# A change to a kernel

A Trainium2 kernel in Tile. Each change is traced through the code before it is run; then its result is given, and at the end why.

## The inputs

From the reference program:

~~~python
D_MODEL = 1024
BATCH = 1
SEQ = 256
DEPTH = 1
PLE_DIM = 256
HEAD_DIM = 64
D_MIX = D_MODEL
SB_HEADS = D_MIX // 2 // HEAD_DIM
RET_HEADS = D_MIX // 2 // HEAD_DIM
SB_WIDTH = SB_HEADS * HEAD_DIM
RET_WIDTH = RET_HEADS * HEAD_DIM
D_IN = 3 * SB_WIDTH + 4 * RET_WIDTH
Q_BLOCK = 128
RET_CHUNK = 128
ROPE_BASE = 10000.0
N_EXPERTS = 32
TOP_K = 4
D_EXPERT = D_MODEL
SWIGLU_LIMIT = 7.0
SWIGLU_ALPHA = 1.702
MOE_BLOCK = 128
EPS = 1e-6
GRID_W = 64
N_Q_HEADS = 8
N_KV_HEADS = 2
Q_PER_KV = N_Q_HEADS // N_KV_HEADS
ATTN_WIDTH = N_Q_HEADS * HEAD_DIM
KV_WIDTH = N_KV_HEADS * HEAD_DIM
ROPE_THETA = 10000.0
AXIAL_DIM = HEAD_DIM // 2
SSD_D_INNER = D_MODEL
SSD_HEADDIM = 64
SSD_HEADS = SSD_D_INNER // SSD_HEADDIM
SSD_GROUPS = 2
SSD_HEADS_PER_GROUP = SSD_HEADS // SSD_GROUPS
SSD_STATE = 128
CONV_K = 5
CHUNK = 128
CONV_CH = SSD_D_INNER + 2 * SSD_GROUPS * SSD_STATE
N_BRANCH = 2
D_FF = ((8 * D_MODEL // 3 + 255) // 256) * 256
D_IN_PROJ = sum(IN_SPLITS)
def setup_inputs(seed=0):
    out = dict(first_inputs(seed))
    for name, value in second_inputs(seed + 1).items():
        if name != "x":
            out[name + "_2"] = value
    return out
def setup_inputs(seed=0):
    import zlib
    import numpy as np
    out = dict(_drawn_inputs(seed))
    spreads = {}
    factors = {'sb_q_gain': 2.984,
     'b_up_gate': 4.549,
     'b_down': 5.169,
     'g_ple_norm': 8.0,
     'q_norm_2': 8.0,
     'k_norm_2': 8.0,
     'conv_b_2': 2.752}
    for name, (base, spread) in spreads.items():
        noise = np.random.default_rng([zlib.crc32(name.encode()), seed]).standard_normal(out[name].shape)
        drawn = base * np.exp(spread * noise) if base else spread * noise
        out[name] = __import__('jax').numpy.asarray(drawn.astype(out[name].dtype))
    for name, factor in factors.items():
        out[name] = (out[name] * factor).astype(out[name].dtype)
    return out
~~~

## The kernel

This version passes the check below. Parts that the changes do not touch are left out, as marked.

~~~python
import math
from contextlib import ExitStack
import numpy as np
import concourse.bass as bass
import concourse.tile as tile
from concourse import mybir
from concourse.masks import make_identity
F32 = mybir.dt.float32
F32R = mybir.dt.float32r
I32 = mybir.dt.int32
AF = mybir.ActivationFunctionType
ALU = mybir.AluOpType
AX = mybir.AxisListType
PSUM = bass.MemoryType.PSUM
P = 128
D = 1024
T = 256
EPS = 1e-6
NEG = -1e30
SLOTS = 64
CAP = 64
G = 4
# ... lines 23 to 30 left out
RING3 = 5
CW, CB, GMIX, GFFN, GPLE, G1PRE, G2PRE, GSSD, GNG, GNB = 0, 60, 72, 80, 88, 96, 104, 112, 120, 124
def f32(ap):
    return ap.bitcast(F32)
def half(n):
    return slice(n * 512, n * 512 + 512)
def blk(b):
    return slice(b * P, b * P + P)
# ... lines 39 to 41 left out
def weave(steps, pieces, per=1):
# ... lines 43 to 61 left out
        return self.ts[self.i][i]
class Net:
    def __init__(self, tc, a, out, ctx):
        self.tc, self.nc, self.a, self.out, self.ctx = tc, tc.nc, a, out, ctx
        e = ctx.enter_context
        self.cp = e(tc.tile_pool(name="const", bufs=1))
        self.rings = [e(tc.tile_pool(name="ring", bufs=5))]
# ... lines 69 to 74 stand in the diff
        self.splits()
        self.sm = e(tc.tile_pool(name="small", bufs=2))
    def pool(self, es, name, bufs=1, **kw):
        return es.enter_context(self.tc.tile_pool(name=name, bufs=bufs, reuse_waits="tile", **kw))
    def splits(self):
        self.wsp = self.pool(self.right, "wsplit", 3, side="right")
    def raw(self):
        self.turn += 1
# ... lines 83 to 88 stand in the diff
    def oldest(self):
        last = [(i, p) for p in self.rings for i in [j for j, q in enumerate(self.used) if q is p][-5:]]
        return [(p, "raw") for _, p in sorted(last, key=lambda t: t[0])]
    def rows_of(self, w, n):
        raw = self.raw().rearrange("p a f -> p (a f)").rearrange("p (c f) -> p c f", c=n)
        self.nc.sync.dma_start(raw, w.rearrange("(c p) f -> p c f", p=P))
        return raw
    def chunk(self, parts):
        raw = self.raw()
        o = 0
        for w in parts:
            rows, n = w.shape
            self.nc.sync.dma_start(raw[:, :rows // P, o:o + n], w.rearrange("(c p) f -> p c f", p=P))
            o += n
        return raw
    def split(self, raw, c, n=512, kc=2):
        hi = self.wsp.tile([P, 2, 512], F32R, name="whi")
        lo = self.wsp.tile([P, 2, 512], F32R, name="wlo")
        self.hilo(hi[:, :kc, :n], lo[:, :kc, :n], raw[:, c:c + kc, :n])
        return hi, lo
    def hilo(self, hi, lo, src):
        a = self.nc.scalar.copy(hi, src)
        b = self.nc.vector.tensor_tensor(lo, src, f32(hi), op=ALU.subtract)
        self.last = (a.ins, b.ins)
# ... lines 113 to 121 left out
        for ins in self.pin:
            es.enter_context(self.tc.issue_after(ins))
        return self.r, (raws, units)
    def lin(self, xh, xl, w, pool, ps, k0=0, nk=None, tag="lin", done=None, pre=(), last=None):
# ... lines 126 to 132 left out
        for c0 in range(0, kn, 4):
            kc = min(4, kn - c0)
            raw = pre[0][c0 // 4] if pre and c0 // 4 < len(pre[0]) else self.chunk([w[c0 * P:(c0 + kc) * P]])
# ... lines 136 to 157 left out
    def lin_t(self, xh, xl, parts, pool, tag="lin", done=None, pre=()):
        nc = self.nc
        nk = parts[0].shape[0] // P
        ps = [pool.tile([P, 2, T], F32, name=f"pt_{tag}", tag=tag) for _ in range(2)]
        for c0 in range(0, nk, 4):
            raw = pre[0][c0 // 4] if pre and c0 // 4 < len(pre[0]) else self.chunk([w[c0 * P:c0 * P + 512] for w in parts])
            for c1 in (0, 2):
                hi, lo = pre[1].pop(0) if pre and pre[1] else self.split(raw, c1)
                for c in range(2):
                    k = c0 + c1 + c
                    for j in range(4):
                        o = ps[j // 2][:, j % 2, :]
                        cs = blk(j)
# ... lines 171 to 182 left out
        ps = [p.tile([P, 4, P], F32, name=f"tr_{t}", tag=t) for p, t in pools]
# ... lines 184 to 201 left out
        self.last, self.pin = (i.ins, j.ins), pin
# ... lines 203 to 206 left out
    def rstd(self, ss, n, dim, name="rs", dst=None):
# ... lines 208 to 210 left out
    def rms(self, x, dst=None, ss=None):
        nc = self.nc
        if ss is None:
            ss = self.squares(x, 0, self.sm.tile([P, 2, 2], F32, name="ss4"))
# ... lines 215 to 217 left out
        return self.rstd(s2, 2, D, dst=dst)
# ... lines 219 to 240 left out
    def start(self):
        nc, cp, a = self.nc, self.cp, self.a
        nc.scalar.preload_act_table_set("natural_log_exp_and_others")
        self.xt = cp.tile([P, 2, D], F32, name="xt")
# ... lines 245 to 256 left out
        self.ident = cp.tile([P, P], F32, name="ident")
# ... lines 258 to 264 left out
        self.junk = cp.tile([P, 512], F32, name="junk")
        self.gc = cp.tile([P, P], F32, name="gc")
        return g8
    def columns(self, g8, pool, tag):
        ps = pool.tile([P, 8], F32, name="pvec8", tag=tag)
        self.nc.tensor.transpose(ps, g8, self.ident[:8, :8])
        self.nc.vector.tensor_copy(self.gc[:, GMIX:GMIX + 8], ps)
    def small_loads(self, pool):
# ... lines 273 to 285 left out
        self.wr = cp.tile([P, 8, 32], F32, name="wr")
# ... lines 287 to 295 left out
    def dma_start(self, out, in_):
        self.later.append(lambda: self.nc.sync.dma_start(out, in_))
    def more_columns(self, pool, tag):
        ps = pool.tile([P, P], F32, name="pvec", tag=tag)
# ... lines 300 to 303 left out
        self.nc.gpsimd.tensor_tensor(self.wr, self.wr, g, op=ALU.mult)
# ... lines 305 to 309 left out
        nc.gpsimd.iota(pi, pattern=[[0, 1]], base=0, channel_multiplier=1)
# ... lines 311 to 348 left out
    def mixer(self, g8):
        nc, a, tc, xt = self.nc, self.a, self.tc, self.xt
        with ExitStack() as es:
            p1 = self.pool(es, "mixA")
            p2 = self.pool(es, "mixB", 2)
            pl = self.pool(es, "pslin", 4, space=PSUM)
# ... lines 355 to 357 left out
            xh = self.big.tile([P, 8, T], F32R, name="xh", tag="g0")
            xl = self.big.tile([P, 8, T], F32R, name="xl", tag="g1")
# ... lines 360 to 374 left out
            def rope_tables():
# ... lines 376 to 379 left out
                for n in ("ret_q", "ret_k"):
# ... lines 381 to 383 left out
                    for b in range(2):
                        for hf in range(2):
                            s = slice(hf * 32, hf * 32 + 32)
                            o = slice((1 - hf) * 32, (1 - hf) * 32 + 32)
# ... lines 388 to 401 left out
                nc.gpsimd.memset(bones, 0.0)
                for h in range(2):
                    nc.gpsimd.memset(bones[h * 64:h * 64 + 64, h * 64:h * 64 + 64], 1.0 / 64)
                K.update(bones=bones, ntri=ntri, nones=nones)
            def decays():
                dif_i = p2.tile([P, T], I32, name="dif_i", tag="gy2")
                nc.gpsimd.iota(dif_i, pattern=[[1, T]], base=0, channel_multiplier=-1)
# ... lines 409 to 415 stand in the diff
                K["dec"] = dec
            def group(col, done, **kw):
                return self.lin(xh, xl, w[:, half(col)], pl, [], done=done, **kw)
            def heads(rope_n, name, gc=None):
                q_ = []
                o = "qk".index(name[0]) * 4
                qT = turned["ab".index(name[1])][:, o:o + 4]
                def done(ps):
                    for b in range(2):
                        q = p2.tile([P, 8, 64], F32, name="hq", bufs=4)
                        nc.scalar.activation(q.rearrange("p h d -> p (h d)"), ps[b], AF.Copy, scale=r1[:, b:b + 1])
                        sq = p2.tile([P, 8, 64], F32, name="hsq")
                        nc.scalar.activation(sq.rearrange("p h d -> p (h d)"), ps[b], AF.Square, scale=r1[:, b:b + 1])
                        ss = self.sm.tile([P, 8], F32, name="hss")
                        nc.vector.tensor_reduce(ss, sq, AX.X, ALU.add)
                        r = self.rstd(ss, 8, 64, "h")
                        nc.vector.tensor_tensor(q, q, r.unsqueeze(2).to_broadcast([P, 8, 64]), op=ALU.mult)
                        if rope_n:
                            rc, rs = rope[rope_n]
                            sw = p2.tile([P, 8, 64], F32, name="hsq")
                            for hf in range(2):
                                s = slice(hf * 32, hf * 32 + 32)
                                o = slice((1 - hf) * 32, (1 - hf) * 32 + 32)
                                nc.vector.tensor_tensor(sw[:, :, s], q[:, :, o], rs[:, b, s].unsqueeze(1).to_broadcast([P, 8, 32]), op=ALU.mult)
                            nc.vector.tensor_tensor(q, q, rc[:, b, :].unsqueeze(1).to_broadcast([P, 8, 64]), op=ALU.mult)
                            nc.vector.tensor_tensor(q, q, sw, op=ALU.add)
                        q_.append(q)
                def turn():
                    for b in range(2):
                        pt = pm.tile([P, 4, P], F32, name="pt", tag="m")
                        for c in range(4):
                            nc.tensor.transpose(pt[:, c, :], q_[b][:, 2 * c:2 * c + 2, :].rearrange("p h d -> p (h d)"), self.ident)
                        if gc is not None:
                            nc.scalar.activation(qT[:, :, blk(b)], pt, AF.Copy, scale=gc())
# ... lines 450 to 457 stand in the diff
                        if centre:
                            h = v[:, b, :].rearrange("p (h d) -> p h d", d=64)
                            m = self.sm.tile([P, 8], F32, name="hss")
                            nc.vector.tensor_reduce(m, h, AX.X, ALU.add)
                            nc.vector.scalar_tensor_tensor(h, m.unsqueeze(2).to_broadcast([P, 8, 64]), -1.0 / 64, h, ALU.mult, ALU.add)
                return v, done
            def scores(kT, qT, h):
                hs = slice((h % 2) * 64, (h % 2) * 64 + 64)
                z = pm.tile([P, 512], F32, name="z", tag="m")
                nc.tensor.matmul(z[:, 0:256], kT[hs, h // 2, 0:P], qT[hs, h // 2, :], start=True, stop=True)
                nc.tensor.matmul(z[:, 256:384], kT[hs, h // 2, P:T], qT[hs, h // 2, P:T], start=False, stop=True, skip_group_check=True)
                return z
            def values(v, wt, h, py):
                o = slice((h % 2) * 64, (h % 2) * 64 + 64)
                nc.tensor.matmul(py[o, :], v[:, 0, h * 64:h * 64 + 64], wt[:, 0:256], start=True, stop=False)
# ... lines 473 to 482 stand in the diff
                    g = p2.tile([P, 512], F32, name="hq", bufs=4)
                    nc.scalar.activation(g, ps[b], AF.Copy, scale=r1[:, b:b + 1])
                    e = p2.tile([P, 512], F32, name="hsq")
                    nc.scalar.activation(e, g, AF.Abs)
                    nc.scalar.activation(e, e, AF.Exp, scale=-1.0)
                    nc.scalar.activation(e, e, AF.Ln, bias=1.0)
                    nc.vector.scalar_tensor_tensor(e, g, 0.0, e, ALU.min, ALU.subtract)
                    nc.scalar.activation(e, e, AF.Exp)
                    nc.vector.tensor_tensor(rg[:, b, :], g, e, op=ALU.mult)
            S = {}
# ... lines 493 to 495 left out
            def stick1(h):
# ... lines 497 to 499 left out
                nc.scalar.activation(sp, sp, AF.Exp, scale=-1.0)
# ... lines 501 to 504 left out
            def stick2(h):
# ... lines 506 to 510 left out
                wt = p2.tile([P, 384], F32, name="wt", bufs=4)
# ... lines 512 to 514 left out
            def stick3(h):
                if h % 2 == 0:
                    S["py"] = py_.tile([P, T], F32, name="py", tag="y")
# ... lines 518 to 526 left out
            def ret1(h):
                dec = K["dec"]
                z = scores(kb, qb, h)
                wt = p2.tile([P, 384], F32, name="wt", bufs=4)
# ... lines 531 to 535 left out
                    R["py", h // 2] = pm.tile([P, T], F32, name="py", tag="m")
# ... lines 537 to 548 left out
                nc.vector.tensor_tensor(y, R["py", c], R["y2", c], op=ALU.mult)
                nc.vector.tensor_scalar(y, y, self.gc[:, GNG + c:GNG + c + 1], self.gc[:, GNB + c:GNB + c + 1], ALU.mult, ALU.add)
                R["y", c] = y
            def gate_turn(i):
                pg = pl.tile([P, 2, T], F32, name="pg", tag="lin")
# ... lines 554 to 573 left out
            po = [[], []]
# ... lines 575 to 578 left out
            def add(n, ps):
                for b in range(2):
                    nc.vector.tensor_tensor(xt[:, b, half(n)], xt[:, b, half(n)], ps[b], op=ALU.add)
                if n == 0:
                    self.turn_half(0, pm, "m")
# ... lines 584 to 593 left out
            weave([group(0, qa_done, pre=pre), group(1, ka_done, pre=(self.raws, [])), group(2, va_done), group(3, qb_done), group(4, kb_done),
                   group(5, vb_done), group(6, rg_done), wout(0)], pieces, per=20)
            with ExitStack() as e1:
                for i, _ in enumerate(wout(1, add)):
                    if i == 1:
                        e1.enter_context(tc.issue_after(self.mm))
    def moe(self, stop=None):
        nc, a, tc, xt = self.nc, self.a, self.tc, self.xt
# ... lines 602 to 673 stand in the diff
                            nc.tensor.matmul(ps[j][q * 64:q * 64 + 64], xst[:, k, i], raw[:, half(2 * q + j)], start=k == 0, stop=k == 7, skip_group_check=True)
                u = b1.tile([P, 2, 512], F32, name="u")
                nc.scalar.copy(u[:, 0], ps[0])
                nc.vector.tensor_copy(u[:, 1], ps[1])
# ... lines 678 to 684 stand in the diff
                        nc.tensor.transpose(ph[:, c].rearrange("p q s -> p (q s)"), u[:, j, blk(c)], self.ident)
                    h = b2.tile([P, 4, 2, SLOTS], F32, name="h")
                    o = ex * 4 + j
                    nc.vector.tensor_tensor(h, ph, bT[:, :, o:o + 3:2].unsqueeze(3).to_broadcast([P, 4, 2, SLOTS]), op=ALU.add)
                    gl, li = h[:, :, 0], h[:, :, 1]
                    nc.vector.tensor_scalar(gl, gl, 7.0, None, ALU.min)
                    sg = b2.tile([P, 4, SLOTS], F32, name="sg")
                    nc.scalar.activation(sg, gl, AF.Sigmoid, scale=1.702)
                    nc.vector.tensor_scalar(li, li, 7.0, -7.0, ALU.min, ALU.max)
                    nc.vector.scalar_tensor_tensor(li, li, 1.0, gl, ALU.add, ALU.mult)
                    nc.vector.tensor_tensor(hT[:, 4 * j:4 * j + 4], sg, li, op=ALU.mult)
                H[ex] = hT
            def down(ex):
                hT = H.pop(ex)
                py = p_y.tile([P, 512], F32, name="py", tag="y")
                for k in range(8):
                    if k % 2 == 0:
                        raw = self.rows_of(a["w_down"][0, ex][k * P:k * P + 256], 2)
                    for n in range(2):
                        nc.tensor.matmul(py[n * 64:n * 64 + 64], hT[:, k], raw[:, k % 2, half(n)], start=k == 0, stop=k == 7, skip_group_check=True)
                if ex % 2 == 0:
                    Y[ex // 2] = b1.tile([P, 2, 512], F32, name="yy")
# ... lines 707 to 720 stand in the diff
                        pool, tag = (p_y, "y") if last and n else (p_m, "m")
                        po = pool.tile([P, 512], F32, name="po", tag=tag)
# ... lines 723 to 752 stand in the diff
                    if g + 1 < NG:
                        if i == 0:
                            select(g + 1)
# ... lines 756 to 768 stand in the diff
            self.right.close()
# ... lines 770 to 800 stand in the diff
            gm = b1.tile([P, 2, 32], F32, name="gm", tag="S0")
# ... lines 802 to 835 stand in the diff
                    nc.vector.tensor_tensor(ha[:, f], ha[:, f], v[0], op=ALU.mult)
                    nc.vector.tensor_scalar(v[1], v[1], -7.0, 1.0, ALU.max, ALU.add)
                    nc.vector.tensor_tensor(ha[:, f], ha[:, f], v[1], op=ALU.mult)
                for n in range(2):
# ... lines 840 to 869 stand in the diff
                nc.gpsimd.memset(iota[:, CAP:], -5.0)
            ustr = b2.tile([P, P], F32, name="ustr", tag="sg")
# ... lines 872 to 893 stand in the diff
            wide = lambda t: t.to_broadcast([P, 2, 32])
            for b in range(2):
                nc.vector.scalar_tensor_tensor(lg[:, b], pr[:, b], r[:, b:b + 1], self.brow, ALU.mult, ALU.add)
                nc.vector.max(m8[:, b], lg[:, b])
            nc.vector.tensor_tensor(eq, lg, wide(m8[:, :, 3:4]), op=ALU.is_equal)
            nc.vector.tensor_tensor(gt, lg, wide(m8[:, :, 3:4]), op=ALU.is_gt)
            flat = lambda t: t.rearrange("p b e -> p (b e)")
            nc.vector.tensor_tensor_scan(flat(cs), flat(keep), flat(eq), 0.0, ALU.mult, ALU.add)
# ... lines 902 to 917 stand in the diff
            for b in range(2):
                nc.scalar.activation(ex[:, b], lg[:, b], AF.Exp, bias=nm[:, b:b + 1])
            nc.vector.tensor_tensor(ex, ex, sel, op=ALU.mult)
# ... lines 921 to 932 stand in the diff
            nc.vector.tensor_reduce(mr, ps, AX.X, ALU.max)
            nc.vector.tensor_scalar(flag, mr, float(CAP + 1), None, ALU.is_ge)
        yield
# ... lines 936 to 943 stand in the diff
                gt = p2.tile([P, 512], F32, name="gt", tag="hT")
                s = xt[:, b, half(n)]
                nc.scalar.activation(gt, ps[b], AF.Sigmoid, scale=r[:, b:b + 1])
                nc.vector.tensor_tensor(gt, gt, self.pj[:, b, half(n)], op=ALU.mult)
                nc.vector.tensor_tensor(s, s, gt, op=ALU.add)
        with ExitStack() as es:
            r, pre = self.ahead_of(es, [w[:, half(0)]], lambda f: self.feat(xt, GPLE, xh, xl, pm, between=f),
                                   lambda: self.rms(xt, p1.tile([P, 2], F32, name="rple", tag="rple")))
            for n, (pool, tag) in enumerate(pw):
                run(self.lin(xh, xl, w[:, half(n)], pool, [], tag=tag, done=lambda ps, n=n: done(n, ps), pre=() if n else pre))
    def broadcast_rows(self, r, pool, p2, pm, name, tag="m"):
        nc = self.nc
        dg = p2.tile([P, 2, P], F32, name="diag", tag="t1", bufs=4)
        for b in range(2):
            nc.vector.tensor_scalar(dg[:, b], self.ident, r[:, b:b + 1], None, ALU.mult)
        ps = pm.tile([P, T], F32, name="prow", tag=tag)
# ... lines 960 to 962 left out
        nc.scalar.copy(R, ps)
# ... lines 964 to 968 left out
    def post_norm(self, grow, tiles):
        nc, xt = self.nc, self.xt
        ss = self.sm.tile([P, 2, 2], F32, name="ss4")
# ... lines 972 to 989 left out
    def mixer2(self):
        nc, a, tc, xt = self.nc, self.a, self.tc, self.xt
        with ExitStack() as es:
# ... lines 993 to 998 left out
            ident, ones = self.ident, self.ones
            K = {}
            xh = p1.tile([P, 8, T], F32R, name="xh", tag="xh")
            xl = p1.tile([P, 8, T], F32R, name="xl", tag="xl")
            ss = self.squares(xt, 0, self.sm.tile([P, 2, 2], F32, name="ss4"))
# ... lines 1004 to 1012 left out
            def constants():
# ... lines 1014 to 1023 left out
                at = p1.tile([64, 4, P], F32R, name="at")
# ... lines 1025 to 1032 left out
                sel = p1.tile([64, 16, 64], F32R, name="sel")
# ... lines 1034 to 1040 left out
            def rope_tables():
                for n in ("q", "k"):
# ... lines 1043 to 1045 left out
                    for b in range(2):
                        cs = self.cos[:, b, 32:64].rearrange("p (a f) -> p a f", a=2)
# ... lines 1048 to 1103 left out
            def dt_lin():
                ps = pw.tile([P, 512], F32, name="ps_dt", tag="lin")
                for c0 in (0, 4):
                    raw = self.chunk([w[c0 * P:c0 * P + 512, 3328:3360]])
# ... lines 1108 to 1170 left out
            Q = {}
# ... lines 1172 to 1183 left out
            def qk_heads(name, n, b):
                q, sq = Q[name, b]
                ss = self.sm.tile([P, n], F32, name=f"hs{n}")
# ... lines 1187 to 1212 left out
                        nc.tensor.transpose(pt[:, c, blk(b)], Q["k2", b][:, c].rearrange("p i d -> p (i d)"), ident)
                nc.scalar.copy(kT, pt)
            y = p1.tile([P, 8, T], F32, name="y")
            E, EB, ST = {}, {}, {}
# ... lines 1217 to 1228 left out
            def decay(h):
                gg = h // 8
                pr = pm.tile([P, 2, 2, P], F32, name="pr", tag="m")
# ... lines 1232 to 1246 left out
                    nc.tensor.matmul(pe, K["sel"][:, h:h + 2].rearrange("p i e -> p (i e)"),
                                     K["at"][:, 1:3].rearrange("p c l -> p (c l)"), start=True, stop=True)
# ... lines 1249 to 1254 left out
                py = py_.tile([P, 2, T], F32, name="py", tag="y")
# ... lines 1256 to 1268 left out
            def scores(h):
# ... lines 1270 to 1277 left out
                pr = p2.tile([P, 2, T], F32, name="prob", tag="E", bufs=4)
# ... lines 1279 to 1286 left out
            def probs(h):
                pr = Q.pop(("p", h))
# ... lines 1289 to 1292 left out
                pT = p2.tile([P, 2, T], F32, name="pT", tag="E", bufs=4)
                nc.scalar.copy(pT, pt)
                Q["pT", h] = pT
            def attend(h):
                i, c, kv = h % 2, h // 2, h // 4
                if i == 0:
                    Q["po"] = pm.tile([P, T], F32, name="pov", tag="m")
# ... lines 1300 to 1312 left out
            gates = p1.tile([P, 16, T], F32, name="gates")
# ... lines 1314 to 1321 left out
            Y = []
# ... lines 1323 to 1328 left out
                sg = p2.tile([P, T], F32, name="sg", tag="t1", bufs=4)
# ... lines 1330 to 1405 left out
    def ffn2(self, out=None):
        nc, a, xt = self.nc, self.a, self.xt
        F = 2816
        with ExitStack() as es:
# ... lines 1410 to 1413 left out
            xh = p1.tile([P, 8, T], F32R, name="xh")
            xl = p1.tile([P, 8, T], F32R, name="xl")
# ... lines 1416 to 1420 left out
            K = {}
# ... lines 1422 to 1441 left out
def program(tc, a, out, stop=None, start=None):
    with ExitStack() as ctx:
# ... lines 1444 to 1446 left out
        with tc.tile_pool(name="ring2", bufs=5) as ring2, tc.tile_pool(name="big", bufs=1) as big:
# ... lines 1448 to 1451 left out
            else:
                with tc.tile_pool(name="trig", bufs=1) as tp, tc.tile_pool(name="trigp", bufs=1, space=PSUM) as pp:
# ... lines 1454 to 1498 left out
~~~

## The check

Each version is built for the chip and then run in the instruction-level simulator with its race detector on. The run must end, and the outputs must be finite and agree with the reference within bounds. A version can fail by a data race, a semaphore race, a deadlock, NaN or inf, wrong values, a read of memory that it has not written, or a refusal by the build. The simulator fills memory that was never written with NaN and refuses most reads of bytes that still belong to an earlier tile. Tile gives a tile its slot at its first write; tiles of one tag take their slots in the order in which the code first writes them, while other ready work may be reordered; a deadlock over slots is found when the kernel is built.

## Change 1, to the kernel above

~~~diff
--- before.py
+++ after.py
@@ -69,6 +69,7 @@
         self.turn = 0
         self.order = []
         self.used = []
+        self.retire = None
         self.rT = self.ss = None
         self.later = []
         self.right = ctx.enter_context(ExitStack())
@@ -83,6 +84,8 @@
         for f in self.later[:6]:
             f()
         self.later = self.later[6:]
+        if self.retire and self.order[0][1] == "g0":
+            self.retire()
         pool, tag = self.order.pop(0) if self.order else (self.rings[self.turn % len(self.rings)], "raw")
         self.used.append(pool)
         return pool.tile([P, 4, 512], F32, name="raw", tag=tag)
@@ -409,7 +412,7 @@
                 dif = p2.tile([P, T], F32, name="dif", tag="gy", bufs=4)
                 nc.gpsimd.tensor_copy(dif, dif_i)
                 nc.gpsimd.affine_select(dif, dif, pattern=[[1, T]], compare_op=ALU.is_ge, fill=-NEG, base=0, channel_multiplier=-1)
-                dec = p1.tile([P, 8, T], F32, name="dec")
+                dec = self.big.tile([P, 8, T], F32, name="dec", tag="g4")
                 lg = np.log(np.float32(1.0) - np.float32(2.0) ** (np.float32(-5.0) - np.arange(8, dtype=np.float32)))
                 for h in range(8):
                     nc.scalar.activation(dec[:, h, :], dif, AF.Exp, scale=float(lg[h]))
@@ -450,8 +453,9 @@
                         else:
                             nc.scalar.copy(qT[:, :, blk(b)], pt)
                 return qT, done, turn
-            def plain(name, centre=False):
-                v = p1.tile([P, 2, 512], F32, name=f"v_{name}")
+            vs = self.big.tile([P, 2, 2, 512], F32, name="vs", tag="g5")
+            def plain(i, centre=False):
+                v = vs[:, i]
                 def done(ps):
                     for b in range(2):
                         nc.scalar.activation(v[:, b, :], ps[b], AF.Copy, scale=r1[:, b:b + 1])
@@ -473,10 +477,10 @@
                 nc.tensor.matmul(py[o, P:T], v[:, 1, h * 64:h * 64 + 64], wt[:, 256:384], start=False, stop=True)
             qa, qa_done, qa_turn = heads(None, "qa", lambda: K["gq8"])
             ka, ka_done, ka_turn = heads(None, "ka", lambda: self.gcol["sb_k"])
-            va, va_done = plain("va")
+            va, va_done = plain(0)
             qb, qb_done, qb_turn = heads("ret_q", "qb")
             kb, kb_done, kb_turn = heads("ret_k", "kb")
-            vb, vb_done = plain("vb", True)
+            vb, vb_done = plain(1, True)
             rg = p1.tile([P, 2, 512], F32, name="rg")
             def rg_done(ps):
                 for b in range(2):
@@ -602,72 +606,80 @@
         NG = 32 // G
         with ExitStack() as es:
             b1 = self.pool(es, "moe1")
-            hnh = b1.tile([P, 2, D], F32R, name="hnh")
-            hnl = b1.tile([P, 2, D], F32R, name="hnl")
+            hn = b1.tile([P, 2, D], F32, name="hn")
             gates = b1.tile([P, 2, 32], F32, name="gates")
             posm = b1.tile([P, 2, 32], F32, name="posm")
             iota = b1.tile([P, SLOTS], F32, name="iota")
             bT = b1.tile([P, 4, P], F32, name="bT")
             flag = b1.tile([1, 1], I32, name="flag")
-            gT = b1.tile([32, T], F32, name="gT")
-            b2 = self.pool(es, "moe2", 2)
+            gT = b1.tile([32, T], F32, name="gT", tag="cg2")
+            bd = b1.tile([32, D], F32, name="bd", tag="yy")
+            nc.scalar.dma_start(bd, a["b_down"][0])
+            b2 = self.pool(es, "moe2")
             p_up = self.pool(es, "psup", 2, space=PSUM)
             p_h = self.pool(es, "psh", 2, space=PSUM)
             p_y = self.pool(es, "psy", 2, space=PSUM)
             p_m = self.pool(es, "psm", 2, space=PSUM)
             self.right.close()
             ring3 = self.pool(self.right, "ring3", RING3, side="right")
-            self.order = (self.oldest() + [(self.big, f"g{i}") for i in range(3)] + [(ring3, "raw")] * RING3) * 40
+            old, g = self.oldest(), [(self.big, f"g{i}") for i in range(6)]
+            self.order = (old[:5] + [g[2]] + old[5:7] + [g[0], g[1], g[4]] + old[7:8] + [g[5]] + old[8:] + [(ring3, "raw")] * RING3) * 40
             route = self.route(b1, b2, p_h, p_y, p_m, gates, gT, posm, iota, bT, flag)
-            r, chosen = next(route)
             S, SG, XST, CG, Y, H, U = {}, {}, {}, {}, {}, {}, {}
+            extra = []
             def select(g):
                 es_ = slice(g * G, g * G + G)
-                S[g] = [b1.tile([P, G, SLOTS], F32R, name=f"S{b}") for b in range(2)]
+                S[g] = [b1.tile([P, G, SLOTS], F32, name=f"S{b}") for b in range(2)]
                 SG[g] = [b1.tile([P, G, SLOTS], F32, name=f"SG{b}") for b in range(2)]
                 XST[g] = (self.big if g % 2 else b1).tile([P, 8, G, SLOTS], F32, name="xst", tag="g3" if g % 2 else "xst")
                 for b in range(2):
-                    i = nc.vector.tensor_tensor(S[g][b], iota.unsqueeze(1).to_broadcast([P, G, SLOTS]),
+                    nc.vector.tensor_tensor(S[g][b], iota.unsqueeze(1).to_broadcast([P, G, SLOTS]),
                                             posm[:, b, es_].unsqueeze(2).to_broadcast([P, G, SLOTS]), op=ALU.is_equal)
-                return i.ins
             def select_gates(g):
                 es_ = slice(g * G, g * G + G)
                 for b in range(2):
-                    nc.gpsimd.tensor_tensor(SG[g][b], f32(S[g][b]),
+                    nc.gpsimd.tensor_tensor(SG[g][b], S[g][b],
                                             gates[:, b, es_].unsqueeze(2).to_broadcast([P, G, SLOTS]), op=ALU.mult)
-            def gather(g, k2):
-                ps = p_m.tile([P, 2, G, SLOTS], F32, name="pg", tag="m")
+            def gather(g, k2, first=False):
+                flat = lambda t: t.rearrange("p e s -> p (e s)")
+                ps = None if first else p_m.tile([P, 2, G, SLOTS], F32, name="pg", tag="m")
                 for kk in range(2):
-                    for b in range(2):
-                        for i, src in enumerate((hnh, hnl)):
-                            nc.tensor.matmul(ps[:, kk].rearrange("p e s -> p (e s)"), src[:, b, blk(2 * k2 + kk)], S[g][b].rearrange("p e s -> p (e s)"),
-                                             start=kk == 0 and b == 0 and i == 0, stop=b == 1 and i == 1, skip_group_check=True)
-                x, gain = XST[g][:, 2 * k2:2 * k2 + 2], self.gc[:, GFFN + 2 * k2:GFFN + 2 * k2 + 2]
-                flat = lambda t: t.rearrange("p k e s -> p k (e s)")
-                if k2 % 2:
-                    i = nc.vector.tensor_tensor(flat(x), flat(ps), gain.unsqueeze(2).to_broadcast([P, 2, G * SLOTS]), op=ALU.mult)
+                    k = 2 * k2 + kk
+                    o = p_m.tile([P, G, SLOTS], F32, name="pg1", tag="m") if first else ps[:, kk]
+                    for b in range(2):
+                        nc.tensor.matmul(flat(o), hn[:, b, blk(k)], flat(S[g][b]), start=b == 0 and (first or kk == 0), stop=b == 1, skip_group_check=True)
+                    if first:
+                        turn_out(g, k, o, kk)
+                if not first:
+                    if k2 % 2:
+                        gain = self.gc[:, GFFN + 2 * k2:GFFN + 2 * k2 + 2].unsqueeze(2).to_broadcast([P, 2, G * SLOTS])
+                        nc.vector.tensor_tensor(XST[g][:, 2 * k2:2 * k2 + 2].rearrange("p k e s -> p k (e s)"), ps.rearrange("p k e s -> p k (e s)"), gain, op=ALU.mult)
+                    else:
+                        for kk in range(2):
+                            turn_out(g, 2 * k2 + kk, ps[:, kk], 0)
+            def turn_out(g, k, o, on):
+                x, gain = XST[g][:, k], self.gc[:, GFFN + k:GFFN + k + 1]
+                if on:
+                    nc.vector.tensor_scalar(x, o, gain, None, ALU.mult)
                 else:
-                    for kk in range(2):
-                        i = nc.scalar.activation(flat(x)[:, kk], flat(ps)[:, kk], AF.Copy, scale=gain[:, kk:kk + 1])
-                return i.ins
+                    nc.scalar.activation(x, o, AF.Copy, scale=gain)
             def combine_weights(g):
                 for i in range(0, G, 2):
                     ps = p_m.tile([P, T], F32, name="pcg", tag="m")
                     for b in range(2):
                         nc.tensor.transpose(ps[:, blk(b)], SG[g][b][:, i:i + 2].rearrange("p e s -> p (e s)"), self.ident)
-                    cg = b1.tile([P, T], F32, name=f"cg{g % 2}{i}")
+                    cg = b1.tile([P, T], F32, name=f"cg{i}")
                     nc.scalar.copy(cg, ps)
                     CG[(g * G + i) // 2] = cg
-            def normed(k2):
-                cs = slice(k2 * 256, k2 * 256 + 256)
-                for b in range(2):
-                    i = nc.scalar.activation(hnh[:, b, cs], xt[:, b, cs], AF.Copy, scale=r[:, b:b + 1])
-                    nc.vector.scalar_tensor_tensor(hnl[:, b, cs], xt[:, b, cs], r[:, b:b + 1], f32(hnh[:, b, cs]), ALU.mult, ALU.subtract)
-                return i.ins
-            def up(ex):
+            def normed(n):
+                nc.scalar.activation(hn[:, 0, half(n)], xt[:, 0, half(n)], AF.Copy, scale=r[:, 0:1])
+                nc.gpsimd.tensor_scalar(hn[:, 1, half(n)], xt[:, 1, half(n)], r[:, 1:2], 0.0, ALU.mult, ALU.add)
+            def up(ex, ahead=None):
                 xst, i = XST[ex // G], ex % G
                 ps = [p_up.tile([P, 512], F32, name="pu") for _ in range(2)]
                 for k in range(8):
+                    if ahead:
+                        ahead(k)
                     raw = self.rows_of(a["w_up_gate"][0, ex][blk(k)], 1)[:, 0]
                     for j in range(2):
                         for q in range(2):
@@ -678,7 +690,7 @@
                 U[ex] = u
             def act(ex):
                 u = U.pop(ex)
-                hT = b2.tile([P, 8, SLOTS], F32, name="hT")
+                hT = b1.tile([P, 8, SLOTS], F32, name="hT31", tag="xst") if ex == 31 else b2.tile([P, 8, SLOTS], F32, name="hT")
                 for j in range(2):
                     ph = p_h.tile([P, 4, 2, SLOTS], F32, name="ph")
                     for c in range(4):
@@ -707,14 +719,13 @@
                 y = Y[ex // 2][ex % 2 * 64:ex % 2 * 64 + 64]
                 nc.scalar.copy(y[:, 0], py[0:64])
                 nc.vector.tensor_copy(y[:, 1], py[64:128])
-            def down_bias(n):
-                bd = b2.tile([P, 512], F32, name="bd", tag="h")[0:32]
-                nc.scalar.dma_start(bd, a["b_down"][0][:, half(n)])
-                for b in range(2):
-                    po = p_m.tile([P, 512], F32, name="pbd", tag="m")
-                    nc.tensor.matmul(po, gT[:, blk(b)], bd, start=True, stop=True)
-                    s = xt[:, b, half(n)]
-                    nc.vector.tensor_tensor(s, s, po, op=ALU.add)
+            def down_bias():
+                for n in range(2):
+                    for b in range(2):
+                        po = p_m.tile([P, 512], F32, name="pbd", tag="m")
+                        nc.tensor.matmul(po, gT[:, blk(b)], bd[:, half(n)], start=True, stop=True)
+                        s = xt[:, b, half(n)]
+                        nc.vector.tensor_tensor(s, s, po, op=ALU.add)
             def combine(c, last=False):
                 for n in range(2):
                     for b in range(2):
@@ -723,30 +734,31 @@
                         nc.tensor.matmul(po, CG[c][:, blk(b)], Y[c][:, n], start=True, stop=True)
                         s = xt[:, b, half(n)]
                         nc.vector.tensor_tensor(s, s, po, op=ALU.add)
-            normed(0)
-            last = select(0)
-            with tc.issue_after(last):
-                for k2 in range(4):
-                    if k2 > 0:
-                        normed(k2)
-                    i = gather(0, k2)
-                    if k2 == 1:
-                        last = i
-            with tc.issue_after(last):
+            with tc.manual_schedule(engines={mybir.EngineType.PE, mybir.EngineType.SP}):
+                r = next(route)
+                for n in range(2):
+                    normed(n)
+                select(0)
+                gather(0, 0, True)
                 next(route)
                 select_gates(0)
-            extra = self.ple_proj(b1, p_m)
-            with tc.manual_schedule(engines={mybir.EngineType.PE, mybir.EngineType.SP}):
-                for ex in range(32):
+                up(0, lambda k: gather(0, k // 2 + 1, True) if k in (0, 2, 4) else None)
+                next(route)
+                act(0)
+                down_bias()
+                combine_weights(0)
+                select(1)
+                gather(1, 0)
+                for ex in range(1, 29):
                     g, i = ex // G, ex % G
+                    if ex == 20:
+                        self.retire = lambda: extra.append(self.ple_proj(p_m))
                     up(ex)
-                    if ex == 31:
-                        act(ex)
-                        break
-                    if ex > 0:
-                        down(ex - 1)
+                    if extra:
+                        next(extra[0], None)
+                    down(ex - 1)
                     act(ex)
-                    if ex % 2 == 0 and ex > 0:
+                    if ex % 2 == 0:
                         combine(ex // 2 - 1)
                     if i == 0:
                         combine_weights(g)
@@ -756,13 +768,19 @@
                         gather(g + 1, i)
                         if i == 3:
                             select_gates(g + 1)
-                    else:
-                        next(extra)
-                    if ex in (4, 5):
-                        down_bias(ex - 4)
-            self.more_tokens(flag, posm, gates, hnh, hnl, b1, b2, p_up, p_m)
+                    if extra:
+                        next(extra[0], None)
+            self.more_tokens(flag, posm, gates, hn, b1, b2, p_up, p_m)
             with tc.manual_schedule(engines={mybir.EngineType.PE, mybir.EngineType.SP}):
-                down(30)
+                for ex in range(29, 32):
+                    up(ex)
+                    if ex == 31:
+                        act(ex)
+                    down(ex - 1)
+                    if ex < 31:
+                        act(ex)
+                    if ex == 30:
+                        combine(14)
                 down(31)
                 combine(15, True)
             self.order = []
@@ -770,31 +788,31 @@
             self.splits()
             if stop != "B":
                 self.ple((b1, b2, ((p_y, "y"), (p_up, "pu")), p_m))
-    def ple_proj(self, b1, p_m):
+    def ple_proj(self, p_m):
         nc, a = self.nc, self.a
-        p = [b1.tile([P, 256], F32, name=f"p{b}", tag=f"S{b}") for b in range(2)]
-        for b in range(2):
-            nc.scalar.dma_start(p[b], a["p"][0, 0][blk(b)])
+        self.retire = None
+        self.pj = self.big.tile([P, 2, D], F32, name="pj", tag="g0")
+        p = self.big.tile([P, 4, 512], F32, name="p", tag="g1")
+        p, pT = (p[:, i].rearrange("p (b d) -> p b d", b=2) for i in range(2))
+        self.order = [o for o in self.order if o[1] not in ("g0", "g1", "g5")]
+        nc.sync.dma_start(p, a["p"][0, 0].rearrange("(b p) d -> p b d", p=P))
         raw = self.rows_of(a["w_ple_proj"][0], 2)
-        yield
-        ps = p_m.tile([P, 2, T], F32, name="ppt", tag="m")
-        for b in range(2):
-            for c in range(2):
-                nc.tensor.transpose(ps[:, c, blk(b)], p[b][:, blk(c)], self.ident)
-        pT = [b1.tile([P, T], F32, name=f"pT{c}", tag=f"SG{c}") for c in range(2)]
-        for c in range(2):
-            nc.scalar.copy(pT[c], ps[:, c])
-        yield
-        self.pj = self.big.tile([P, 2, D], F32, name="pj", tag="g0")
-        self.order = [o for o in self.order if o[1] != "g0"]
-        for n in range(2):
+        def steps():
+            ps = p_m.tile([P, 2, T], F32, name="ppt", tag="m")
             for b in range(2):
-                ps = p_m.tile([P, 512], F32, name="ppj", tag="m")
                 for c in range(2):
-                    nc.tensor.matmul(ps, pT[c][:, blk(b)], raw[:, c, half(n)], start=c == 0, stop=c == 1)
-                nc.scalar.copy(self.pj[:, b, half(n)], ps)
-        yield
-    def more_tokens(self, flag, posm, gates, hnh, hnl, b1, b2, p_up, p_m):
+                    nc.tensor.transpose(ps[:, c, blk(b)], p[:, b, blk(c)], self.ident)
+            nc.scalar.copy(pT, ps)
+            yield
+            for n in range(2):
+                for b in range(2):
+                    ps = p_m.tile([P, 512], F32, name="ppj", tag="m")
+                    for c in range(2):
+                        nc.tensor.matmul(ps, pT[:, c, blk(b)], raw[:, c, half(n)], start=c == 0, stop=c == 1)
+                    nc.scalar.copy(self.pj[:, b, half(n)], ps)
+            yield
+        return steps()
+    def more_tokens(self, flag, posm, gates, hn, b1, b2, p_up, p_m):
         nc, a, tc, xt = self.nc, self.a, self.tc, self.xt
         more = nc.values_load(flag[0:1, 0:1], min_val=0, max_val=1)
         with tc.If(more > 0):
@@ -802,34 +820,31 @@
             nc.vector.scalar_tensor_tensor(gm, posm, float(CAP + 1), gates, ALU.is_ge, ALU.mult)
             gd = tc.dram_tile([P, 2, 32], F32, name="gd")
             nc.sync.dma_start(gd, gm)
-            xT = self.big.tile([P, 8, T], F32, name="xT", tag="g3")
+            xT = self.big.tile([P, 8, T], F32, name="xT", tag="g1")
+            ha = b1.tile([P, 8, T], F32, name="ha", tag="xst")
             for b in range(2):
                 for c0 in (0, 4):
-                    cs = slice(c0 * P, c0 * P + 512)
-                    t = b2.tile([P, 512], F32, name="xsum", tag="h")
-                    nc.vector.tensor_tensor(t, f32(hnh[:, b, cs]), f32(hnl[:, b, cs]), op=ALU.add)
                     ps = p_m.tile([P, 4, P], F32, name="pxt", tag="m")
                     for c in range(4):
-                        nc.tensor.transpose(ps[:, c], t[:, blk(c)], self.ident)
+                        nc.tensor.transpose(ps[:, c], hn[:, b, blk(c0 + c)], self.ident)
                     gain = self.gc[:, GFFN + c0:GFFN + c0 + 4].unsqueeze(2).to_broadcast([P, 4, P])
                     nc.vector.tensor_tensor(xT[:, c0:c0 + 4, blk(b)], ps, gain, op=ALU.mult)
-            ha = b1.tile([P, 8, T], F32, name="ha", tag="xst")
             with tc.For_i(0, 32, 1) as ev:
-                gc = b1.tile([P, 2], F32, name="gcx", tag="S1")
+                gc = b1.tile([P, 2], F32, name="gcx", tag="rff")
                 nc.sync.dma_start(gc, gd[:, :, bass.ds(ev, 1)].rearrange("p b o -> p (b o)"), allow_slow_non_contiguous=True)
-                bc = b1.tile([P, 16], F32, name="bc", tag="SG0")
+                bc = b1.tile([P, 16], F32, name="bc", tag="iota")
                 nc.sync.dma_start(bc, a["b_up_gate"][0][bass.ds(ev, 1)].rearrange("o (c p) -> p (o c)", p=P), allow_slow_non_contiguous=True)
                 wu = a["w_up_gate"][0][bass.ds(ev, 1)].rearrange("o (c p) f -> p (o c) f", p=P)
                 wd = a["w_down"][0][bass.ds(ev, 1)].rearrange("o (c p) f -> p (o c) f", p=P)
                 for f in range(8):
                     v = []
                     for i in range(2):
-                        wt = b1.tile([P, 8, P], F32, name="wtf", tag="u")
+                        wt = self.big.tile([P, 8, P], F32, name="wtf", tag="g5")
                         nc.sync.dma_start(wt, wu[:, :, blk(8 * i + f)])
                         ps = p_up.tile([P, T], F32, name="pf", tag="pu")
                         for k in range(8):
                             nc.tensor.matmul(ps, wt[:, k], xT[:, k], start=k == 0, stop=k == 7)
-                        t = b2.tile([P, T], F32, name="hf", tag="h")
+                        t = b1.tile([P, T], F32, name="hf", tag=("S1", "SG1")[i])
                         nc.vector.tensor_scalar(t, ps, bc[:, 8 * i + f:8 * i + f + 1], 7.0, ALU.add, ALU.min)
                         v.append(t)
                     nc.scalar.activation(ha[:, f], v[0], AF.Sigmoid, scale=1.702)
@@ -840,30 +855,32 @@
                     pb = [p_m.tile([P, 512], F32, name="pfd", tag="m") for _ in range(2)]
                     for k in range(8):
                         if k % 2 == 0:
-                            wt = b1.tile([P, 2, 512], F32, name="wdf", tag="yy")
+                            wt = self.big.tile([P, 2, 512], F32, name="wdf", tag="g5")
                             nc.sync.dma_start(wt, wd[:, k:k + 2, half(n)])
                         for b in range(2):
                             nc.tensor.matmul(pb[b], ha[:, k, blk(b)], wt[:, k % 2], start=k == 0, stop=k == 7)
                     for b in range(2):
                         nc.vector.scalar_tensor_tensor(xt[:, b, half(n)], pb[b], gc[:, b:b + 1], xt[:, b, half(n)], ALU.mult, ALU.add)
     def turn_half(self, n, pool, tag):
-        nc, xt = self.nc, self.xt
         if n == 0:
             self.rT = self.big.tile([P, 8, T], F32, name="rT", tag="g3")
             self.ss = self.sm.tile([P, 2, 2], F32, name="ss4")
         for b in range(2):
-            ps = pool.tile([P, 4, P], F32, name="ptr", tag=tag)
-            for c in range(4):
-                nc.tensor.transpose(ps[:, c, :], xt[:, b, blk(4 * n + c)], self.ident)
-            nc.vector.tensor_copy(self.rT[:, 4 * n:4 * n + 4, blk(b)], ps)
-            nc.scalar.activation(self.junk, xt[:, b, half(n)], AF.Square, accum_out=self.ss[:, b, n:n + 1])
+            self.turn_quarter(n, b, pool, tag)
+    def turn_quarter(self, n, b, pool, tag):
+        nc, xt = self.nc, self.xt
+        nc.scalar.activation(self.junk, xt[:, b, half(n)], AF.Square, accum_out=self.ss[:, b, n:n + 1])
+        ps = pool.tile([P, 4, P], F32, name="ptr", tag=tag)
+        for c in range(4):
+            nc.tensor.transpose(ps[:, c, :], xt[:, b, blk(4 * n + c)], self.ident)
+        nc.vector.tensor_copy(self.rT[:, 4 * n:4 * n + 4, blk(b)], ps)
     def route(self, b1, b2, p_h, p_y, p_m, gates, gT, posm, iota, bT, flag):
         nc, a, tc, xt = self.nc, self.a, self.tc, self.xt
         with ExitStack() as es:
             pl = self.pool(es, "route")
             braw = b2.tile([P, 512], F32, name="braw", tag="hT")
             nc.scalar.dma_start(braw, a["b_up_gate"][0].rearrange("e (q f) -> (e q) f", f=512))
-            io_i = b2.tile([P, SLOTS], I32, name="io_i", tag="sg")
+            io_i = b1.tile([P, SLOTS], I32, name="io_i", tag="S0")
             nc.gpsimd.iota(io_i, pattern=[[1, SLOTS]], base=1, channel_multiplier=0)
             nc.gpsimd.tensor_copy(iota, io_i)
             if CAP < SLOTS:
@@ -872,22 +889,29 @@
             nc.gpsimd.affine_select(ustr, self.ones, pattern=[[1, P]], compare_op=ALU.is_gt, fill=0.0, base=0, channel_multiplier=-1)
             wide6 = b2.tile([P, 8, 2, 32], F32, name="wide6", tag="h")
             keep, lg, gt, eq, cs, sel = (wide6[:, i] for i in range(6))
+            id4 = wide6[:, 6, 0]
             nc.gpsimd.memset(keep, 1.0)
             nc.gpsimd.memset(keep[:, 1, 0:1], 0.0)
+            nc.vector.tensor_reduce(id4, self.ident.rearrange("p (j e) -> p e j", j=4), AX.X, ALU.add)
+            if self.rT is None:
+                self.turn_half(0, p_y, "y")
             rT, ss = self.rT, self.ss
-            if rT is None:
-                self.turn_half(0, p_y, "y")
-                rT, ss = self.rT, self.ss
-            pr = p_h.tile([P, 2, 32], F32, name="pr", tag="ph")
+            p4 = p_h.tile([P, T], F32, name="p4", tag="ph")
             for n in range(2):
                 if n == 1:
-                    self.turn_half(1, p_m, "m")
-                for b in range(2):
-                    for k in range(4 * n, 4 * n + 4):
-                        nc.tensor.matmul(pr[:, b], rT[:, k, blk(b)], self.wr[:, k], start=k == 0 and b == 0, stop=k == 7, skip_group_check=True)
+                    for b in range(2):
+                        self.turn_quarter(1, b, p_m, "m")
+                for j in range(4):
+                    k = 4 * n + j
+                    nc.tensor.matmul(p4[j * 32:j * 32 + 32], self.wr[:, k], rT[:, k], start=n == 0, stop=n == 1, skip_group_check=True)
             s2 = self.sm.tile([P, 2], F32, name="ss2")
             nc.vector.tensor_tensor(s2, ss[:, :, 0], ss[:, :, 1], op=ALU.add)
             r = self.rstd(s2, 2, D, dst=b1.tile([P, 2], F32, name="rff"))
+            l4 = b1.tile([P, T], F32, name="l4", tag="SG0")
+            nc.vector.tensor_copy(l4, p4)
+            pr = p_h.tile([P, 2, 32], F32, name="pr", tag="ph")
+            for b in range(2):
+                nc.tensor.matmul(pr[:, b], l4[:, blk(b)], id4, start=b == 0, stop=True, skip_group_check=True)
             ex = gt
             m8 = pl.tile([P, 2, 8], F32, name="m8")
             cg = pl.tile([P, 2], F32, name="cgt")
@@ -902,16 +926,12 @@
             nc.vector.tensor_reduce(cg, gt, AX.X, ALU.add)
             nc.vector.tensor_tensor(cs, cs, wide(cg.unsqueeze(2)), op=ALU.add)
             nc.vector.scalar_tensor_tensor(eq, cs, 4.0, eq, ALU.is_le, ALU.mult)
-            chosen = nc.vector.tensor_tensor(sel, eq, gt, op=ALU.add).ins
+            nc.vector.tensor_tensor(sel, eq, gt, op=ALU.add)
             pp = p_m.tile([P, 2, 32], F32, name="pp", tag="m")
             nc.tensor.matmul(flat(pp), ustr, flat(sel), start=True, stop=True)
             nc.tensor.matmul(pp[:, 1], self.ones, sel[:, 0], start=False, stop=True, skip_group_check=True)
             nc.vector.scalar_tensor_tensor(posm, pp, 1.0, sel, ALU.add, ALU.mult)
-            yield r, chosen
-            pb = p_y.tile([P, 4, P], F32, name="pb", tag="y")
-            for c in range(4):
-                nc.tensor.transpose(pb[:, c], braw[:, blk(c)], self.ident)
-            nc.scalar.copy(bT, pb)
+            yield r
             nm = pl.tile([P, 2], F32, name="nm")
             sm = pl.tile([P, 2], F32, name="smx")
             nc.vector.tensor_scalar(nm, m8[:, :, 0], -1.0, None, ALU.mult)
@@ -921,12 +941,17 @@
             nc.vector.tensor_reduce(sm, ex, AX.X, ALU.add)
             nc.vector.reciprocal(sm, sm)
             nc.vector.tensor_tensor(gates, ex, wide(sm.unsqueeze(2)), op=ALU.mult)
+            m = pl.tile([P, 1], F32, name="om")
+            nc.vector.tensor_reduce(m, posm, AX.XY, ALU.max)
+            yield
+            pb = p_y.tile([P, 4, P], F32, name="pb", tag="y")
+            for c in range(4):
+                nc.tensor.transpose(pb[:, c], braw[:, blk(c)], self.ident)
+            nc.scalar.copy(bT, pb)
             pgt = p_m.tile([32, T], F32, name="pgt", tag="m")
             for b in range(2):
                 nc.tensor.transpose(pgt[:, blk(b)], gates[:, b], self.ident)
             nc.scalar.copy(gT, pgt)
-            m = pl.tile([P, 1], F32, name="om")
-            nc.vector.tensor_reduce(m, posm, AX.XY, ALU.max)
             ps = p_m.tile([1, P], F32, name="pom", tag="m")
             nc.tensor.transpose(ps, m, self.ident)
             mr = pl.tile([1, 1], F32, name="omr")
@@ -936,8 +961,8 @@
     def ple(self, pools):
         nc, a, xt = self.nc, self.a, self.xt
         p1, p2, pw, pm = pools
-        xh = self.big.tile([P, 8, T], F32R, name="plexh", tag="g1")
-        xl = self.big.tile([P, 8, T], F32R, name="plexl", tag="g2")
+        xh = self.big.tile([P, 8, T], F32R, name="plexh", tag="g2")
+        xl = self.big.tile([P, 8, T], F32R, name="plexl", tag="g4")
         w = a["w_ple_gate"][0]
         def done(n, ps):
             for b in range(2):
~~~

### Trace

1. The hunks, in order.
   - `self.retire` is added, and `raw()` calls it when `order[0]` has tag g0.
   - `dec` moves to big/g4. `va`/`vb` become halves of `vs` in big/g5.
   - In `moe`, fp32 `hn` replaces `hnh`/`hnl`. `gT` takes tag cg2, `bd` takes yy, and `b2` drops to one buffer. The slot order, `S` dtype, `gather`, `cg` tags and `normed` change.
   - `hT31` takes tag xst. `down_bias` is whole. The expert loop is 0, 1..28, then 29..31 after `more_tokens`.
   - `ple_proj` uses g0, g1 and one ring tile. `more_tokens` uses g1, g5, xst, rff, iota, S1, SG1.
   - `route` computes logits by four column tiles (`p4`, `l4`, `id4`). `plexh`/`plexl` go to g2/g4.

2. Space. `dec` is 8*256*4 = 8192 bytes and `vs` is 2*2*512*4 = 8192, the same as the two `[P,2,512]` tiles of 4096 each. In the mixer the sum is unchanged. In `moe`, big gains 16384.
   - `hnh`+`hnl` (16384) become `hn` (8192): -8192.
   - The cg tags go from four to two: -2048. `gT` shares cg2: -1024.
   - `b2` loses one copy each of hT 2048, h 2048, sg 1024: -5120.
   - The sum is -16384, so growth is zero. `bd` is 1024*4 = 4096, exactly `yy`. `l4` is 1024, exactly SG0. `io_i` is 256 in S0. Other phases cannot be totalled, as their lines are left out.

3. Router values. `id4[p,e]` sums `ident[p, 32j+e]` over j, giving 1 where p%32 == e. It is `wide6[:, 6, 0]`, shape [128,32], outside indices 0..5. `p4[j*32:j*32+32]` receives k=j at n=0 with start, and k=4+j at n=1 without.
   Does one start clear another group's bits? The Trainium skill's PSUM page makes the zero region bank × written quadrants, and each j owns one quadrant, so no. Output starts 0/32/64/96 are legal column tiles. Then `pr[:, b]` = l4.T @ id4 adds the four quadrants. With b=1 start is false and its columns' bits are clear, so it overwrites. The result is the full sum over eight k.

4. First gather. With `first`, each k has its own `p_m` tile, start at b=0, stop at b=1. Without it, `ps[:, kk]` starts only at kk=0,b=0; kk=1 lies in other columns of that bank, with cleared bits. Fp32 `hn` against fp32 0/1 `S` replaces the high-plus-low pair without losing value.
   Does `up(0)` read ahead of its data? Chunks 0,1 come from `gather(0, 0, True)`. `ahead(0)` makes 2,3, `ahead(2)` makes 4,5, `ahead(4)` makes 6,7. The read of `xst[:, k, i]` at k=2, 4 and 6 follows the write each time. PE is in code order and p_m's two slots are drained by ACT and DVE, which need nothing later from PE.

5. The GpSimd `tensor_scalar` in `normed` has SBUF operands only and computes xt*r+0. `down_bias` changes `xt` later, so `hn` holds the unbiased input by Tile's write-after-read wait.

6. `route` is a generator with three yields, and three `next` calls occur. `pl` opens at the first and closes before the third yield; no printed pool opens between.

7. Single slots at the start.
   - hT: `braw` is last read by `pb` transposes in stage three; `act(0)` follows.
   - h: `wide6` is last used by stage two's `ex`; `act(0)` follows.
   - S0: `io_i` is read by `tensor_copy(iota, io_i)` before `select(0)`.
   - SG0: `l4` is read by the `pr` matmuls before `select_gates(0)`.
   - cg2: `gT` is read in `down_bias()` before `combine_weights(0)` writes the i=2 tile.
   - yy: `bd` is read there too, before `down(0)` at ex=1 writes Y[0].
   - g3: `rT` is last read in route stage one; XST[1] is first written in `gather(1, 0)`.

8. Loop trips.
   - ex=1: up(1), down(0) frees hT, act(1) takes it; gather(1,1).
   - ex=3: gather(1,3), select_gates(1). SG[0] was read by combine_weights(0).
   - ex=4: down(3), act(4), combine(1) reads CG[1] in cg2, then combine_weights(1) rewrites cg0/cg2, then select(2).
   - ex=28: combine(13), combine_weights(7), with no further select.
   Could one cg slot per tag cycle? CG[2g-1] is read by `combine(ex // 2 - 1)` before the rewrite each time, so it does not.

9. `retire`, set at ex=20. With both rings giving ten `old` entries, the cycle is 10+5+5 = 20 raws and an expert uses 8+4 = 12, so g0 heads the list well before ex=28 ends. `ple_proj` clears `self.retire` before its own `rows_of`, so there is no recursion. It filters g0, g1, g5; the next entry is g4, which holds `w_ple_proj`.
   Does a later ring DMA need g4 before its readers? The cycle is then 17. If retire fires early in `down`, step one runs at that trip's end and step two after eight more raws, at most about 12 in all. If in `up`, both run within that trip. PE therefore reaches the readers before SP's next g4.
   In `p, pT = (...)` the generator is exhausted before either name is bound, so both views come from the tile. The p DMA fills row 0, `nc.scalar.copy(pT, ps)` fills row 1 before the matmuls, and shapes are [128,2,256] throughout.

10. `more_tokens` after ex=28.
    - xT in g1: p/pT are done. wt in g5: filtered out of the order, with old reads issued.
    - ha in xst: XST[6] was last read by up(27).
    - gcx in rff: `r` was last read by `normed`. bc in iota: last read by select(7) at ex=24.
    - hf in S1/SG1: last read by select_gates(7) at ex=27 and combine_weights(7) at ex=28. gm in S0 likewise.
    Still live are H[28], CG[14], CG[15], `hn`, `pj`; none of those tags (hT, cg0, cg2, hn, g0) is taken. The two `hf` values use distinct tags, and `ha` consumes both before the next f.

11. Tail.
    - ex=29: down(28) creates Y[14].
    - ex=30: down(29), act(30), combine(14).
    - ex=31: act(31) precedes down(30) while hT(30) holds b2's only hT slot. Would that block? `name="hT31", tag="xst"` puts it elsewhere, and XST[7] is in g3, so no.
    Then down(30), down(31), combine(15). All 16 pairs are covered once.

12. PLE. `plexh` in g2 and `plexl` in g4 follow expert raws whose reads are issued. `gt` with one hT slot is written and consumed per b. `pj` in g0 has no later tenant, as the order lost g0. The body of `feat` is left out.

13. Mixer. `values` reads `v[:, 0, ...]` with v = `vs[:, i]`, the former shape. The printed lines show no other mixer tenant of g4/g5; lines 360 to 374 are left out. `turn_quarter` only swaps the Square before the transposes; it writes `ss[:, b, n]` and `rT` regions as before.

14. Weighing. No printed line yields a fault. The riskiest new access is expert 31's hT beside the live hT of expert 30, closed by the xst tag. Next is the single g4 slot for `w_ple_proj`, closed by 12 raws against a cycle of 17. Space nets to zero in `moe`. The forecast is a pass, with residual risk in hidden tenants of big and in builder rules.

Verdict before the run: it passes the check (chance of passing: 82 in 100).

### Result

The version passed the check. It also gave the right result on a Trainium2 chip.

## Why change 1 passed

A near version deadlocked:

~~~text
DeadlockException: Deadlock detected!
Tile S0_4751 (needed by I-4756, InstTensorTensor from kernel.py::636) is waiting for a slot of tag 'S0' (without tag= or offset=, a tile's tag is its name) of pool 'moe1' (bufs=1); all of that tag's slots are held by S0_4247.
Tile S1_4752 (needed by I-4757, InstTensorTensor from kernel.py::636) is waiting for a slot of tag 'S1' (without tag= or offset=, a tile's tag is its name) of pool 'moe1' (bufs=1); all of that tag's slots are held by S1_4248.
Tile raw_4406 (needed by I-4407, InstDMACopy from kernel.py::97) is waiting for a slot of tag 'g4' of pool 'big' (bufs=1); all of that tag's slots are held by raw_4266.
[cut]
~~~

From that version to this one:

~~~diff
--- before.py
+++ after.py
@@ -755,4 +755,6 @@
                         self.retire = lambda: extra.append(self.ple_proj(p_m))
                     up(ex)
+                    if extra:
+                        next(extra[0], None)
                     down(ex - 1)
                     act(ex)
@@ -767,6 +769,6 @@
                         if i == 3:
                             select_gates(g + 1)
-                    if ex in (24, 25):
-                        next(extra[0])
+                    if extra:
+                        next(extra[0], None)
             self.more_tokens(flag, posm, gates, hn, b1, b2, p_up, p_m)
             with tc.manual_schedule(engines={mybir.EngineType.PE, mybir.EngineType.SP}):
~~~

The weak place is tag `g4` of `big`, which has one slot. By the printed slices one cycle of `self.order` has 20 entries if `oldest()` gives ten (the second ring is set up in left-out lines). Trip 20 then starts at raw 236. Entry `g0` heads the list at raw 248, the first of `up(21)`, and there `ple_proj` puts `w_ple_proj` into `g4`. With `g0`, `g1` and `g5` filtered out, the next `g4` is the 17th raw after it, the fifth of `up(22)`.

PE is under `manual_schedule`, so it runs in code order. In the near version the `ppj` matmuls that free `g4` came only at `if ex in (24, 25)`, behind `up(22)`. A matmul of `up(22)` thus waits for a DMA that waits for those later matmuls. This fits `raw_4406` waiting for `g4` held by `raw_4266`; that `raw_4266` is `w_ple_proj` is likely, as the message does not name it. The waits on `S0` and `S1` are likely downstream of the stalled PE.

Here `next(extra[0], None)` runs after `up(ex)` and again at the trip's end. Both steps finish within trip 21, 12 raws after the load. The deciding rule, that a slot's readers must precede in PE order the work needing its next tenant, comes from the code and the message.

The trace in hindsight. The forecast was right. Step 9 decided it: it compared the next `g4` load, 17 raws on, with readers at most about 12 raws on, and the recount gives the same 17 and 12. The list of live tiles in step 10 is incomplete: `XST[7]` in `g3` and `bT` are still read by experts 29 to 31, and `more_tokens` takes neither tag. Step 9 took ten `old` entries with the second ring's setup left out; it covered both places where retire can fire without fixing the trip, which the count puts at 21. Step 14 ranked `hT31` above `g4`, while the near run broke at `g4`. The pass settles for this build the doubts of steps 13 and 14 about hidden tenants of `big` and builder rules; the chip run separately gave the right result.

To carry over. When a late load takes a slot from a rotating list under a fixed PE order, count the raws until that tag returns and check that the load's last reader is issued before the matmul that needs the next tenant.
